# A change to a kernel

A Trainium2 kernel in raw Bass. Each change is traced through the code before it is run; then its result is given, and at the end why.

## The inputs

From the reference program:

~~~python
D_MODEL = 1024
BATCH = 1
SEQ = 512
DEPTH = 1
CTX_LEN = 256
GRID_W = 64
N_MIXERS = 3
ALPHA = (2 * DEPTH) ** 0.25
BETA = (8 * DEPTH) ** -0.25
LN_EPS = 1e-6
RMS_EPS = 1e-6
N_MOD = 6
FFN_HIDDEN = -(-8 * D_MODEL // (3 * 256)) * 256
POOL_WINDOWS = (2, 4, 8, 16)
N_POOL_GROUPS = len(POOL_WINDOWS)
POOL_GROUP_DIM = D_MODEL // N_POOL_GROUPS
HGRN_HEAD_DIM = 128
HGRN_HEADS = D_MODEL // HGRN_HEAD_DIM
HGRN_CHUNK = 64
NA_HEAD_DIM = 64
NA_HEADS = D_MODEL // NA_HEAD_DIM
NA_ROWS = 8
NA_COLS = 16
NA_QBLOCK = 16
NA_KBAND = 32
N_POOL_LAYERS = len(range(0, DEPTH, N_MIXERS))
N_HGRN_LAYERS = len(range(1, DEPTH, N_MIXERS))
N_NA_LAYERS = len(range(2, DEPTH, N_MIXERS))
DEPTH_2 = 2
N_MIXERS_2 = 2
N_MLA_LAYERS = (DEPTH_2 + 1) // N_MIXERS_2
N_HYENA_LAYERS = DEPTH_2 // N_MIXERS_2
MLA_HEADS = 8
QK_NOPE_DIM = 128
QK_ROPE_DIM = 64
V_HEAD_DIM = 128
Q_LORA_RANK = 384
KV_LORA_RANK = 256
MLA_IN_DIM = Q_LORA_RANK + KV_LORA_RANK + QK_ROPE_DIM
ROPE_THETA = 10000.0
def setup_inputs(seed=0):
    out = dict(first_inputs(seed))
    for name, value in second_inputs(seed + 1).items():
        if name != "x":
            out[name + "_2"] = value
    return out
def setup_inputs(seed=0):
    import zlib
    import numpy as np
    out = dict(_drawn_inputs(seed))
    spreads = {}
    factors = {'pool_scale': 8.0,
     'mla_g_q_2': 8.0,
     'mla_g_kv_2': 8.0,
     'hy_freq_2': 3.381,
     'ln2_g_2': 2.762,
     'hy_d_bias_2': 2.853,
     'ln2_b_2': 5.025}
    for name, (base, spread) in spreads.items():
        noise = np.random.default_rng([zlib.crc32(name.encode()), seed]).standard_normal(out[name].shape)
        drawn = base * np.exp(spread * noise) if base else spread * noise
        out[name] = __import__('jax').numpy.asarray(drawn.astype(out[name].dtype))
    for name, factor in factors.items():
        out[name] = (out[name] * factor).astype(out[name].dtype)
    return out
~~~

## The kernel

This version passes the check below. Parts that the changes do not touch are left out, as marked.

~~~python
import math
from contextlib import ExitStack
import numpy as np
import concourse.bass as bass
from concourse import mybir
F32 = mybir.dt.float32
F32R = mybir.dt.float32r
I32 = mybir.dt.int32
ACT = mybir.ActivationFunctionType
ALU = mybir.AluOpType
AX_X = mybir.AxisListType.X
P = 128
T = 512
D = 1024
KD = D // P
FF = 2816
KF = FF // P
# ... lines 18 to 20 left out
KQ, KKV = RQ // P, RKV // P
# ... lines 22 to 24 left out
ALPHA_1 = 2.0 ** 0.25
ALPHA_2 = 4.0 ** 0.25
EPS_1, EPS_2, EPS_RMS = 1e-6, 1e-5, 1e-6
# ... lines 28 to 49 left out
FIRST_CHUNK = {}
_at = 0
for _name, _n in STREAM:
    FIRST_CHUNK[_name] = _at
    _at += _n
N_CHUNKS = _at
FFNS = (("up_1", "down_1", None), ("up_2", "down_2", "conv0"), ("up_3", "down_3", "conv1"))
class Signals:
    def __init__(self, new):
        self.w_landed = [new("w_landed_even"), new("w_landed_odd")]
        self.w_hi = new("w_hi")
        self.w_lo = new("w_lo")
        self.w_used = new("w_used")
        self.params_in = new("params_in")
# ... lines 64 to 74 left out
        self.dve_self = new("dve_self")
# ... lines 76 to 82 stand in the diff
        self.sin_arg = new("sin_arg")
# ... lines 84 to 88 left out
        self.taps = new("taps")
        self.decayed = new("decayed")
        self.flt_hi = new("flt_hi")
        self.flt_lo = new("flt_lo")
        self.spectrum = new("spectrum")
        self.odd_copied = new("odd_copied")
# ... lines 95 to 98 left out
        self.diff = new("diff")
# ... lines 100 to 104 left out
        self.x_ready = new("x_ready")
        self.x_sum = new("x_sum")
        self.ln_mean = new("ln_mean")
        self.ln_centred = new("ln_centred")
        self.ln_square = new("ln_square")
        self.sq_added = new("sq_added")
        self.y_sum = new("y_sum")
        self.ln_shift = new("ln_shift")
        self.ln_turned = new("ln_turned")
        self.ln_stat = new("ln_stat")
        self.ln_power = new("ln_power")
        self.ln_rstd = new("ln_rstd")
        self.ln_scaled = new("ln_scaled")
        self.ln_hi = new("ln_hi")
        self.ln_lo = new("ln_lo")
        self.ln_scaled_x = new("ln_scaled_x")
        self.ln_keep = new("ln_keep")
# ... lines 122 to 159 left out
        self.turned = new("turned")
# ... lines 161 to 177 left out
        self.odd_part = new("odd_part")
# ... lines 179 to 191 left out
class Place:
    def __init__(self, nc, at):
        self.nc, self.at = nc, at
    def __call__(self, name, shape, dt=F32):
        t = self.nc.alloc_sbuf_tensor_at(name, shape, dt, offset=self.at)
        self.at += -(-4 * math.prod(shape[1:]) // 64) * 64
        return t
class Buffers:
    def __init__(self, nc, ctx):
        self.ps = ctx.enter_context(nc.psum_tensor("ps", [P, 8, 512], F32))
        low = -(-nc.sbuf_base // 64) * 64
        sb = Place(nc, low)
        self.X = sb("x_residual", [P, KD, T])
        self.AH = sb("act_hi", [P, KD, T], F32R)
        self.AL = sb("act_lo", [P, KD, T], F32R)
        self.WR = sb("w_raw", [P, 2, CHUNK])
        self.WH = sb("w_hi", [P, 2, CHUNK], F32R)
        self.WL = sb("w_lo", [P, 2, CHUNK], F32R)
        self.w_slots = [(self.WH[:, i, :], self.WL[:, i, :]) for i in range(2)]
        self.PV = sb("params", [P, N_PARAMS])
        self.MOD = sb("mod_x", [P, 48])
        self.AFF = sb("affine", [P, 7, 2, KD])
        self.ident = sb("identity", [P, P])
        self.mean_w = sb("mean_weights", [P, P])
        self.lead_w = sb("lead_weights", [P, P])
        self.ones = sb("ones", [P, 1])
        self.stat = sb("stat", [P, 4, 4])
# ... lines 219 to 221 left out
        sb = Place(nc, norm_at)
        self.sq = sb("n_squares", [P, 4, T])
        self.sq_sum = sb("n_sum_of_squares", [P, T])
        self.val = sb("n_values", [P, KD, T])
        stage_at = sb.at
        sb = Place(nc, stage_at)
# ... lines 228 to 233 left out
        sb = Place(nc, stage_at + 14 * 4 * T)
        for e in range(2):
            self.w_slots.append(tuple(sb(f"w_{part}_extra{e}", [P, CHUNK], F32R)[:, :] for part in ("hi", "lo")))
        sb = Place(nc, norm_at)
# ... lines 238 to 240 left out
        sb = Place(nc, stage_at)
        self.MW = sb("mod_ring", [P, 3, D])
        self.c_row = sb("silu_c_row", [P, D])
        self.fw1 = sb("fw1", [HY_EMB, HY_W])
        self.fws = sb("fw23_bias_freq", [HY_W, 2 * HY_W + 4])
        self.fsd = sb("fw_out_sum_diff", [P, 2, 2, D])
        self.decay = sb("decay", [P, 4, T])
        self.flt = sb("filter_taps", [P, 4, T])
# ... lines 249 to 261 stand in the diff
        self.fwo = self.val[0:HY_W, :, :].rearrange("p (o d h) t -> p o d (h t)", o=2, d=2)
        self.tabr = self.WR[:, :, :].rearrange("p s (b m) -> p (s b) m", m=P)
        self.tabh, self.tabl = (t[:, 4:8, :].rearrange("p k (b m) -> p (k b) m", m=P) for t in (self.AH, self.AL))
        sb = Place(nc, norm_at)
        self.QH = sb("q_hi", [P, 6, T], F32R)
        self.QL = sb("q_lo", [P, 6, T], F32R)
        sb.at = max(sb.at, stage_at)
# ... lines 269 to 290 left out
        sb = Place(nc, heads_at)
# ... lines 292 to 294 left out
        sb = Place(nc, norm_at)
# ... lines 296 to 298 left out
        sb.at = max(sb.at, stage_at)
# ... lines 300 to 305 left out
        sb = Place(nc, y_at)
# ... lines 307 to 321 left out
        at, n = PARAMS[name]
        assert k < n
        return self.PV[:, at + k:at + k + 1]
    def par_all(self, name):
        at, n = PARAMS[name]
        return self.PV[:, at:at + n]
    def mod(self, i):
        return self.MOD[:, 8 * i:8 * i + 8]
    def norms(self):
        AFF, par_all = self.AFF, self.par_all
        return (
# ... lines 333 to 335 left out
            (EPS_2, (par_all("f_g0"), par_all("f_b0")), (ALPHA_2, AFF[:, 5, 1, :])),
            (EPS_2, (par_all("a_g1"), par_all("a_b1")), (ALPHA_2, AFF[:, 6, 1, :])),
# ... lines 338 to 346 stand in the diff
BAND_KIND = (0, 1, 1, 2)
TAP_ORDER = (2, 3, 0, 1)
# ... lines 349 to 356 stand in the diff
def unit_parts(v):
# ... lines 358 to 361 left out
    slots, last, at = [], [0, 0], 0
# ... lines 363 to 375 left out
def mod_place(t):
    ring = sum(t >= first for first in MOD_RINGS[1:])
    uses, slot = divmod(t - MOD_RINGS[ring], MOD_SLOTS[ring])
    return ring, slot, uses
# ... lines 380 to 382 left out
    def mark(self, instruction):
        instruction.then_inc(self.sem, 1)
        self.n += 1
        return self.n
def tensor_program(PE, B, S):
    ps, AH, AL = B.ps, B.AH, B.AL
    def mm3(o, lh, ll, rh, rl, start, stop, **kw):
        PE.matmul(o, lh, rh, start=start, stop=False, **kw)
        PE.matmul(o, lh, rl, start=False, stop=False, **kw)
        return PE.matmul(o, ll, rh, start=False, stop=stop, **kw)
    def chunk(c):
        PE.wait_ge(S.w_lo, c + 1)
        return [part.rearrange("p (b m) -> p b m", m=P) for part in B.weights(c)]
    def linear(c, bank, rh, rl):
        wh, wl = chunk(c)
# ... lines 398 to 416 stand in the diff
            PE.wait_ge(S.ln_lo, 8 * i + k + 1)
            for m, (wh, wl) in enumerate(blocks):
                ins = mm3(ps[:, m, :], wh[:, k, :], wl[:, k, :], AH[:, k, :], AL[:, k, :], k == 0, k == KD - 1)
                if k == KD - 1:
                    ins.then_inc(S.w_used, 1)
    def taps(v):
        n, order, kind = unit_parts(v)
        for at, q in enumerate(TAP_ORDER):
            if v:
                PE.wait_ge(S.decayed, 4 * v - 3 + at)
            PE.matmul(ps[:, q, :], B.hidn[:, q * P:(q + 1) * P], B.fsd[:, kind, order, n * 512:(n + 1) * 512],
                      start=True, stop=True).then_inc(S.taps, 1)
    def transform(v, group):
        f, parity = DFT_GROUPS[group]
        kind = v % 2
        bank = 5 if parity else 4 + 2 * f
        if group == 0:
            PE.wait_ge(S.bfly, 4 * v) if v else None
        if group == 3:
            PE.wait_ge(S.odd_copied, 2 * v + 1)
        for k in range(2):
            b = dft_block(kind, parity, k, f)
            q = 2 * parity + k
            PE.wait_ge(S.flt_lo, 4 * v + TAP_ORDER.index(q) + 1)
# ... lines 441 to 446 stand in the diff
        for k in range(KD):
            if k == 1:
                PE.wait_ge(S.odd_copied, 4)
# ... lines 450 to 456 left out
    def pool_linear(cc, v):
        wh, wl = chunk(cc)
        for m in range(4):
# ... lines 460 to 472 left out
            if m == 3:
                ins.then_inc(S.w_used, 1)
            else:
                ins.then_inc(S.pool_done, 1)
    def first_norm_mean():
        for k in range(KD):
# ... lines 479 to 493 stand in the diff
        PE.wait_ge(S.consts_made, 6)
        for layer in range(2):
            PE.wait_ge(S.hid, layer + 1)
            PE.matmul(ps[0:HY_W, 0, :], B.fws[:, layer * HY_W:(layer + 1) * HY_W], B.hidn[0:HY_W, :],
                      start=True, stop=True).then_inc(S.mlp, 1)
        PE.wait_ge(S.hid, 3)
# ... lines 500 to 537 stand in the diff
        PE.wait_ge(S.x_sum, i)
        PE.matmul(ps[:, 6, :], B.lead_w[:, :], B.x_sum[:, :], start=True, stop=True).then_inc(S.ln_mean, 1)
    def keep_busy(c, n):
        high, _ = B.weights(c)
        for _ in range(n):
            PE.matmul(ps[:, 2, :], high[:, 0:P], high[:, 0:T], start=True, stop=True)
    def norm(i):
        follows = AFTER_NORM[i]
        if follows is not None:
            c = FIRST_CHUNK[follows]
            chunk(c)
            PE.wait_ge(S.x_ready, 8 * i + 3)
            keep_busy(c, 6)
# ... lines 551 to 561 stand in the diff
        for m in range(first, KD):
            wh, wl = chunk(FIRST_CHUNK[name] + m)
            if m in (4, 5):
                PE.wait_ge(S.x_ready, 8 * i + m - 3)
# ... lines 566 to 570 left out
            ins.then_inc(S.w_used, 1)
    def ffn(f, i):
# ... lines 573 to 593 stand in the diff
                    PE.wait_ge(S.hidden, j - 1)
                else:
                    PE.wait_ge(S.cv_done, 44 * layer + 2 * (j - 2) + 2)
            linear(base + 2 * j + 1, 2 * u + 1, AH, AL)
        base = FIRST_CHUNK[down]
        after = i + 1
# ... lines 600 to 617 left out
        base = FIRST_CHUNK["mla_in"]
# ... lines 619 to 642 left out
        base = FIRST_CHUNK["mla_heads"]
# ... lines 644 to 751 left out
        base = FIRST_CHUNK["hy_in"]
# ... lines 753 to 853 left out
        base = FIRST_CHUNK["hy_out"]
        blocks = [chunk(base), chunk(base + 1)]
        for low in (0, 4):
# ... lines 857 to 883 left out
def scalar_program(SC, B, S):
    ps, X, AH = B.ps, B.X, B.AH
    def w_hi(c):
        if c >= N_CHUNKS:
            return
        if WEIGHT_SLOTS[c][1]:
            SC.wait_ge(S.w_used, WEIGHT_SLOTS[c][1])
        SC.wait_ge(S.w_landed[c % 2], 16 * (c // 2 + 1))
        SC.activation(B.weights(c)[0], B.WR[:, c % 2, :], ACT.Copy).then_inc(S.w_hi, 1)
    def start():
# ... lines 894 to 902 left out
        for layer in range(3):
# ... lines 904 to 910 left out
        def filter_hi(v):
            for at, q in enumerate(TAP_ORDER):
                SC.wait_ge(S.decayed, 4 * v + at + 1)
                if v:
                    SC.wait_ge(S.spectrum, 4 * v - (1 if q < 2 else 0))
                SC.activation(B.flh[:, q, :], B.flt[:, q, :], ACT.Copy).then_inc(S.flt_hi, 1)
        def odd_part(v, f):
            SC.wait_ge(S.spectrum, 4 * v + (1, 4)[f])
            if v:
                SC.wait_ge(S.bfly, 4 * v)
            SC.activation(B.odd[:, f, :], ps[:, 5, :], ACT.Copy).then_inc(S.odd_copied, 1)
        def diff_whole(k):
            SC.wait_ge(S.diff, k + 1)
            SC.activation(B.hx[:, k, :], B.hx[:, k, :], ACT.Identity,
                          bias=B.MOD[:, k:k + 1]).then_inc(S.diff_whole, 1)
        def diff_hi(k):
            SC.wait_ge(S.diff_whole, k + 1)
# ... lines 928 to 934 stand in the diff
                SC.wait_ge(S.affine, 1)
                SC.wait_ge(S.fw_sums, 2)
                for k in range(KD):
                    SC.activation(B.hx[:, k, :], X[:, k, :], ACT.Identity, bias=B.MOD[:, k:k + 1],
                                  scale=B.AFF[:, 0, 0, k:k + 1]).then_inc(S.pool_in, 1)
# ... lines 940 to 947 left out
            if v == 2:
                for k in range(4, KD):
# ... lines 950 to 1005 stand in the diff
        base = FIRST_CHUNK[up]
        def first(j):
            c, u = base + 2 * j, j % 2
            SC.wait_ge(S.w_used, c + 1)
            if conv is None:
                if j >= 2:
                    SC.wait_ge(S.hidden, j - 1)
                SC.activation(B.CG[:, u, :], ps[:, 2 * u, :], ACT.Silu).then_inc(S.gate, 1)
            else:
                if j >= 2:
                    SC.wait_ge(S.hidden, KF * f + j - 1)
                SC.activation(B.CA[:, u, :], ps[:, 2 * u, :], ACT.Copy,
                              scale=B.par(conv, 3 * j + 1)).then_inc(S.cv_mid, 1)
        def second(j):
            c, u = base + 2 * j + 1, j % 2
            if conv is None:
                return
            SC.wait_ge(S.w_used, c + 1)
            SC.activation(B.CG[:, u, :], ps[:, 2 * u + 1, :], ACT.Copy,
# ... lines 1025 to 1043 stand in the diff
            first(j)
        second(KF - 1)
        base = FIRST_CHUNK[down]
# ... lines 1047 to 1055 left out
    def out_linear(name, i, first=0):
        base = FIRST_CHUNK[name]
# ... lines 1058 to 1064 left out
        base = FIRST_CHUNK["mla_in"]
# ... lines 1066 to 1091 left out
        base = FIRST_CHUNK["mla_heads"]
# ... lines 1093 to 1151 left out
    def hyena():
        base = FIRST_CHUNK["hy_in"]
        def mid(m):
# ... lines 1155 to 1157 left out
            SC.activation(B.U[:, m, :], ps[:, branch_bank(m), :], ACT.Copy,
                          scale=B.par("hy_short", 3 * m + 1)).then_inc(S.branch_mid, 1)
        def split_and_mid(low, high):
            for m in range(low, high):
                if m < 2:
                    w_hi(base + m + 4)
                elif m >= 4:
                    w_hi(base + m + 2)
                mid(m)
# ... lines 1167 to 1173 stand in the diff
            for q in (2 * part, 2 * part + 1):
# ... lines 1175 to 1249 left out
        for m in range(8):
# ... lines 1251 to 1257 stand in the diff
    norm(2)
# ... lines 1259 to 1265 left out
def gpsimd_program(GP, B, S):
    own = Chain(S.pool_self)
    def w_lo(c):
        GP.wait_ge(S.w_hi, c + 1)
        high, low = B.weights(c)
        GP.tensor_tensor(low, B.WR[:, c % 2, :], f32(high),
                         ALU.subtract).then_inc(S.w_lo, 1)
    def w_los(name, skip=0):
        n = dict(STREAM)[name]
        for c in range(FIRST_CHUNK[name] + skip, FIRST_CHUNK[name] + n):
            w_lo(c)
    def power(row):
        return GP.tensor_tensor(B.stat[:, row + 1, :], B.stat[:, row, :], B.minus_half[:, :], ALU.pow)
    def start():
# ... lines 1280 to 1282 left out
        def filter_lo(v):
            for at, q in enumerate(TAP_ORDER):
                GP.wait_ge(S.flt_hi, 4 * v + at + 1)
                GP.tensor_tensor(B.fll[:, q, :], B.flt[:, q, :], f32(B.flh[:, q, :]),
                                 ALU.subtract).then_inc(S.flt_lo, 1)
        def pool_lo(cc):
            for a in range(4):
                k = 4 * cc + a
# ... lines 1291 to 1297 stand in the diff
                pool_lo(0)
# ... lines 1299 to 1310 stand in the diff
        power(0).then_inc(S.ln_power, 1)
        if late:
            w_lo(FIRST_CHUNK[AFTER_NORM[i]] + 2)
# ... lines 1314 to 1320 stand in the diff
            w_lo(follows)
    def attention():
        base = FIRST_CHUNK["mla_in"]
# ... lines 1324 to 1334 left out
        base = FIRST_CHUNK["hy_in"]
# ... lines 1336 to 1396 left out
def vector_program(VE, B, S):
    ps, X, AH, AL = B.ps, B.X, B.AH, B.AL
    own = Chain(S.dve_self)
    def after(t):
        VE.wait_ge(S.dve_self, t)
    def reduced(arg, turns):
        after(own.mark(VE.tensor_scalar(turns, arg, INV_2PI, ROUND, ALU.mult, ALU.add)))
        after(own.mark(VE.tensor_scalar(turns, turns, ROUND, None, ALU.subtract)))
        for part in (PI2_A, PI2_B, PI2_C):
# ... lines 1406 to 1411 stand in the diff
        VE.memset(B.mean_w[:, :], 1.0 / D).then_inc(S.consts_made, 1)
        VE.memset(B.lead_w[:, :], 1.0 / (LEAD * P)).then_inc(S.consts_made, 1)
# ... lines 1414 to 1455 stand in the diff
            arg = B.flt[0:HY_W, 0, :]
            at = 2 * HY_W
# ... lines 1458 to 1463 stand in the diff
                VE.tensor_tensor(B.fsd[0:HY_W, layer, :, :], B.fwo[:, :, 0], B.fwo[:, :, 1],
                                 (ALU.add, ALU.subtract)[layer]).then_inc(S.fw_sums, 1)
            VE.wait_ge(S.silu_c, 1)
            mod_tiles(*((0, 1), (1, 3), (3, 6))[layer])
        def decays(v):
            VE.wait_ge(S.decay_in[v // 4], 16)
            for at, q in enumerate(TAP_ORDER):
                VE.wait_ge(S.taps, 4 * v + at + 1)
                if v:
                    VE.wait_ge(S.flt_lo, 4 * v - 3 + at)
                else:
                    VE.wait_ge(S.hid, 3)
                VE.tensor_tensor(B.flt[:, q, :], ps[:, q, :], B.decay[:, q, :], ALU.mult).then_inc(S.decayed, 1)
        def butterfly(v):
            kind = v % 2
            for f in range(2):
                VE.wait_ge(S.odd_copied, 2 * v + f + 1)
                VE.wait_ge(S.spectrum, 4 * v + (2, 3)[f])
                if v >= 2:
                    VE.wait_ge(S.spec_out[kind], 32 * (v // 2))
                VE.tensor_tensor(B.kspec[:, f, 2 * kind, :], ps[:, 4 + 2 * f, :], B.odd[:, f, :],
                                 ALU.add).then_inc(S.bfly, 1)
                VE.tensor_tensor(B.kspec[:, f, 2 * kind + 1, :], ps[:, 4 + 2 * f, :], B.odd[:, f, :],
# ... lines 1487 to 1493 stand in the diff
            decays(v + 1)
            mod_tiles(middle, high)
# ... lines 1496 to 1503 left out
            elif v in (2, 3):
                cc = v - 2
                for m in range(4 * cc, 4 * cc + 4):
                    if m % 4 == 3:
                        VE.wait_ge(S.w_used, cc + 1)
                    else:
                        VE.wait_ge(S.pool_done, 3 * cc + m % 4 + 1)
# ... lines 1511 to 1523 stand in the diff
        var, d2, sums = B.stat[:, 0, :], B.stat[:, 1, :], B.stat[:, 2:4, :].rearrange("p a b -> p (a b)")
# ... lines 1525 to 1527 left out
        if i:
# ... lines 1529 to 1533 left out
            VE.scalar_tensor_tensor(out=var, in0=B.stat[:, 2, :], scalar=eps, in1=d2, op0=ALU.add,
                                    op1=ALU.subtract).then_inc(S.ln_stat, 1)
            for k in range(1, 5):
                marks[k] = shifted(k)
# ... lines 1538 to 1544 stand in the diff
            VE.scalar_tensor_tensor(out=AL[:, k, :], in0=B.val[:, k, :], scalar=bias[:, k:k + 1],
                                    in1=f32(AH[:, k, :]), op0=ALU.add, op1=ALU.subtract).then_inc(S.ln_lo, 1)
# ... lines 1547 to 1564 left out
    def gather(i, done, banks, factor=None):
        def add(m):
            VE.wait_ge(*done(m))
            return VE.scalar_tensor_tensor(out=X[:, m, :], in0=ps[:, banks[m], :],
                                           scalar=1.0 if factor is None else factor[:, m:m + 1], in1=X[:, m, :],
                                           op0=ALU.mult, op1=ALU.add).then_inc(S.x_ready, 1)
# ... lines 1571 to 1577 stand in the diff
        for m in range(LEAD):
            add(m)
# ... lines 1580 to 1609 left out
        after(own.mark(VE.scalar_tensor_tensor(out=dst[:, 1:T], in0=ps[:, bank, 0:T - 1], scalar=B.par(name, k),
                                               in1=dst[:, 1:T], op0=ALU.mult, op1=ALU.add)))
        return VE.scalar_tensor_tensor(out=dst[:, 0:T - 1], in0=ps[:, bank, 1:T], scalar=B.par(name, k + 2),
                                       in1=dst[:, 0:T - 1], op0=ALU.mult, op1=ALU.add)
    def ffn(f, i):
        up, down, conv = FFNS[f]
        layer = f - 1
        base = FIRST_CHUNK[up]
        def first(j):
            if conv is None:
                return
            VE.wait_ge(S.cv_mid, 44 * layer + 2 * j + 1)
            conv_taps(B.CA[:, j % 2, :], 2 * (j % 2), conv, 3 * j).then_inc(S.cv_done, 1)
# ... lines 1623 to 1640 left out
        first(0)
# ... lines 1642 to 1647 stand in the diff
        gather(i, lambda m: (S.w_used, FIRST_CHUNK[name] + m + 1), OUT_BANKS)
# ... lines 1649 to 1656 left out
        after(own.mark(VE.scalar_tensor_tensor(out=B.turns, in0=angle, scalar=-1.0, in1=angle,
                                               op0=ALU.mult, op1=ALU.max)))
# ... lines 1659 to 1912 left out
def sync_program(SP, B, S, a, out):
    def fetch(c):
        if c >= 2:
            SP.wait_ge(S.w_lo, c - 1)
        SP.dma_start(B.WR[:, c % 2, :], a["w_stream"][c]).then_inc(S.w_landed[c % 2], 16)
    def fetches(low, high):
        for c in range(low, high):
            fetch(c)
    def modulation(low, high):
        for t in range(low, min(high, 48)):
            ring, slot, uses = mod_place(t)
            if uses:
                SP.wait_ge(S.mod_used, t + 1 - MOD_SLOTS[ring])
            elif ring == 1:
                SP.wait_ge(S.mod_used, (10, 15, 16)[slot])
            elif ring == 2 and slot < 3:
# ... lines 1929 to 1934 stand in the diff
        for f in range(2):
            SP.wait_ge(S.bfly, 4 * v + 2 * f + 2)
            SP.dma_start(a["spectra"][order, n, f, :, 2 * kind:2 * kind + 2, :],
                         B.kspec[:, f, 2 * kind:2 * kind + 2, :]).then_inc(S.spec_out[kind], 16)
# ... lines 1939 to 1946 stand in the diff
    SP.dma_start(B.x_tok[:, :, :], a["x_tokens"]).then_inc(S.x_tok_in, 16)
    modulation(17, 19)
    SP.wait_ge(S.dft_lo, 1)
# ... lines 1950 to 1965 stand in the diff
    SP.dma_start(B.posi, a["positions"].broadcast_to([P, T])).then_inc(S.rope_in, 16)
    base_h = FIRST_CHUNK["hy_in"]
# ... lines 1968 to 2014 left out
        S = Signals(lambda name: ctx.enter_context(nc.semaphore("s_" + name)))
        B = Buffers(nc, ctx)
        B.a = a
# ... lines 2018 to 2065 left out
def columns(v):
    return np.asarray(v).reshape(-1, P).T
# ... lines 2068 to 2071 left out
    blocks = w.reshape(KF, P, KD, P).transpose(2, 0, 1, 3).reshape(KF, KD, P, P)
# ... lines 2073 to 2110 left out
def taps(w):
    return w.reshape(3, -1, P).transpose(2, 1, 0).reshape(P, -1)
# ... lines 2113 to 2122 left out
    for layer in range(2):
# ... lines 2124 to 2156 left out
~~~

## The check

Each version is built for the chip and then run in the instruction-level simulator with its race detector on. The run must end, and the outputs must be finite and agree with the reference within bounds. A version can fail by a data race, a semaphore race, a deadlock, NaN or inf, wrong values, a read of memory that it has not written, or a refusal by the build. The simulator fills memory that was never written with NaN and refuses most reads of bytes that still belong to an earlier tile.

## Change 1, to the kernel above

~~~diff
--- before.py
+++ after.py
@@ -76,7 +76,8 @@
         self.act_self = new("act_self")
         self.pool_self = new("pool_self")
         self.silu_c = new("silu_c")
-        self.mod_in = [[new(f"mod_in{ring}_{i}") for i in range(n)] for ring, n in enumerate(MOD_SLOTS)]
+        self.mod_in = [[new(f"mod_in{ring}_{i}") for i in range(n)] for ring, n in enumerate(MOD_SLOTS[:3])]
+        self.mod_in.append(self.mod_in[0])
         self.mod_used = new("mod_used")
         self.affine = new("affine")
         self.mlp = new("mlp")
@@ -249,13 +250,17 @@
         odd_at = sb.at
         self.odd = sb("odd_spectrum", [P, 2, T])
         self.kspec = sb("filter_spectra", [P, 2, 4, T])
+        filter_at = sb.at
         self.flh = sb("filter_taps_hi", [P, 4, T], F32R)
         self.fll = sb("filter_taps_lo", [P, 4, T], F32R)
         self.x_tok = sb("x_tokens", [P, 4, D])
+        assert sb.at <= nc.sbuf_usable_end
         own, shared = [self.MW[:, i, :] for i in range(3)], [self.x_tok[:, i, :] for i in range(4)]
         turned = own[2:] + own[:2]
-        self.mod_slots = (own + shared, turned, turned + shared)
-        assert sb.at <= nc.sbuf_usable_end
+        sb = Place(nc, filter_at)
+        self.mod_late = sb("mod_ring_late", [P, 4, D])
+        late = [self.mod_late[:, i, :] for i in range(4)]
+        self.mod_slots = (own + shared, turned, turned + shared, late)
         sb = Place(nc, odd_at)
         self.zt = sb("positions_features", [HY_EMB, T])
         self.red = sb("sin_turns", [HY_W, T])
@@ -338,9 +343,10 @@
             (EPS_2, None, (par_all("f_g1"), par_all("f_b1"))),
         )
 MOD_ORDER = (1, 0, 2, 3, 4, 5)
-MOD_BATCHES = (10, 16, 22, 28, 34, 40, 45, 48, 48)
-MOD_SLOTS = (7, 3, 7)
-MOD_RINGS = (0, 16, 22, 48)
+MOD_BATCHES = (10, 16, 22, 28, 34, 40)
+MOD_LATE = 40
+MOD_SLOTS = (7, 3, 7, 4)
+MOD_RINGS = (0, 16, 22, MOD_LATE, 48)
 MOD_READS = (16, 24, 40, 48)
 BAND = P + 2 * PAD
 BAND_AT = (0, P - PAD, 2 * P - PAD, T - BAND)
@@ -349,8 +355,9 @@
 LEAD = 5
 AFTER_NORM = ("up_1", "mla_in", "up_2", "hy_in", "up_3", None)
 OUT_BANKS = (0, 1, 2, 3, 0, 1, 4, 5)
+RSTD_BANKS = (7, 3, 3, 3, 3, 3)
 POOL_BANKS = (7, 5) * 4
-EXTRA = {FIRST_CHUNK[name] + 2 + e: e for name in AFTER_NORM[1:5] for e in range(2)}
+EXTRA = {FIRST_CHUNK[name] + 2 + e: e for name in AFTER_NORM[:5] for e in range(2)}
 DFT_GROUPS = ((0, 1), (0, 0), (1, 0), (1, 1))
 def f32(ap):
     return ap.bitcast(F32)
@@ -398,19 +405,6 @@
         for k in range(KD):
             ins = mm3(ps[:, bank, :], wh[:, k, :], wl[:, k, :], rh[:, k, :], rl[:, k, :], k == 0, k == KD - 1)
         ins.then_inc(S.w_used, 1)
-    def two_behind_norm(c, i):
-        blocks = [chunk(c), chunk(c + 1)]
-        behind = 3
-        for k in range(KD + behind):
-            for bank, at in ((0, k), (1, k - behind)):
-                if 0 <= at < KD:
-                    wh, wl = blocks[bank]
-                    if bank == 0:
-                        PE.wait_ge(S.ln_lo, 8 * i + at + 1)
-                    ins = mm3(ps[:, bank, :], wh[:, at, :], wl[:, at, :], AH[:, at, :], AL[:, at, :],
-                              at == 0, at == KD - 1)
-                    if at == KD - 1:
-                        ins.then_inc(S.w_used, 1)
     def three_with_norm(c, i):
         blocks = [chunk(c + m) for m in range(3)]
         for k in range(KD):
@@ -441,6 +435,9 @@
             ins = mm3(ps[:, bank, :], B.tabh[:, b, :], B.tabl[:, b, :], B.flh[:, q, :], B.fll[:, q, :],
                       k == 0, k == 1)
         ins.then_inc(S.spectrum, 1)
+    def unit(v):
+        for group in range(4):
+            transform(v, group)
     def pool_windows():
         PE.wait_ge(S.x_tok_in, 16)
         PE.wait_ge(S.band_in, 16)
@@ -479,15 +476,6 @@
             PE.wait_ge(S.x_ready, k + 1)
             ins = PE.matmul(ps[:, 7, :], B.mean_w[:, :], B.X[:, k, :], start=(k == 0), stop=(k == KD - 1))
         ins.then_inc(S.ln_mean, 1)
-    def first_norm_squares(v):
-        PE.wait_ge(S.odd_copied, 2 * v + 2)
-        for k in range(KD):
-            PE.wait_ge(S.ln_square, k + 1)
-            square = B.sq[:, k, :] if k < 4 else B.val[:, k, :]
-            for q in range(4):
-                ins = PE.matmul(ps[:, 5, q:q + 1], square[:, q * P:(q + 1) * P], B.mean_w[:, 0:1],
-                                start=(k == 0 and q == 0), stop=False, skip_group_check=True)
-        ins.then_inc(S.ln_turned, 1)
     def start():
         PE.wait_ge(S.hy_small_in, 48)
         PE.matmul(ps[0:HY_W, 0, :], B.fw1[:, :], B.zt[:, :], start=True, stop=True).then_inc(S.mlp, 1)
@@ -500,38 +488,40 @@
         PE.wait_ge(S.fw_sums, 2)
         PE.wait_ge(S.skip_in, 16)
         taps(0)
-        for v in range(8):
-            if v < 7:
-                taps(v + 1)
-            for group in range(4):
-                if group == 0:
-                    if v == 2:
-                        PE.wait_ge(S.diff, 8)
-                    elif v in (3, 4):
-                        PE.wait_ge(S.x_ready, 4 * v - 8)
-                    elif v == 6:
-                        PE.wait_ge(S.ln_stat, 1)
-                transform(v, group)
+        for v in range(4):
+            taps(v + 1)
+            if v == 2:
+                PE.wait_ge(S.diff, 8)
+            elif v == 3:
+                PE.wait_ge(S.x_ready, 4)
+            unit(v)
             if v == 1:
                 pool_windows()
             elif v in (2, 3):
                 pool_linear(v - 2, v)
-            elif v == 4:
-                first_norm_mean()
-            elif v == 5:
-                first_norm_squares(v)
-            elif v == 6:
-                PE.wait_ge(S.decayed, 32)
-                inverse_rows_of(0, 3)
+        taps(5)
+        first_norm_mean()
+        PE.wait_ge(S.x_ready, 8)
+        unit(4)
+        taps(6)
+        unit(5)
+        PE.wait_ge(S.ln_centred, 8)
+        PE.wait_ge(S.sq_added, 7)
+        columns(0, B.sq_sum, True).then_inc(S.ln_turned, 1)
+        taps(7)
+        unit(6)
+        inverse_rows_of(0)
+        unit(7)
+        PE.wait_ge(S.decayed, 32)
     def columns(slot, data, start):
         for q in range(4):
             ins = PE.matmul(ps[:, 7, 4 * slot + q:4 * slot + q + 1], data[:, q * P:(q + 1) * P], B.mean_w[:, 0:1],
                             start=(start and q == 0), stop=False, skip_group_check=True)
         return ins
-    def inverse_rows_of(i, bank):
+    def inverse_rows_of(i):
         PE.wait_ge(S.ln_power, i + 1)
         for q in range(4):
-            ins = PE.matmul(ps[:, bank, q * P:(q + 1) * P], B.stat[:, 1, q:q + 1].broadcast_to([P, P]),
+            ins = PE.matmul(ps[:, RSTD_BANKS[i], q * P:(q + 1) * P], B.stat[:, 1, q:q + 1].broadcast_to([P, P]),
                             B.ident[:, :], start=True, stop=True, skip_group_check=True)
         ins.then_inc(S.ln_rstd, 1)
     def leading_mean(i):
@@ -551,11 +541,11 @@
         PE.wait_ge(S.y_sum, i)
         PE.matmul(ps[:, 6, :], B.mean_w[:, :], B.x_sum[:, :], start=True, stop=True).then_inc(S.ln_shift, 1)
         columns(1, B.x_sum, True)
-        PE.wait_ge(S.sq_added, 7 * i)
+        PE.wait_ge(S.sq_added, 7 * i + 7)
         columns(0, B.sq_sum, False).then_inc(S.ln_turned, 1)
         if follows is not None:
             keep_busy(c, 8)
-        inverse_rows_of(i, 3)
+        inverse_rows_of(i)
         if follows is not None:
             keep_busy(c, 10)
     def out_linear(name, i, rh, rl, first=0):
@@ -573,21 +563,16 @@
         up, down, conv = FFNS[f]
         layer = f - 1
         base = FIRST_CHUNK[up]
-        if i:
-            three_with_norm(base, i)
-        else:
-            two_behind_norm(base, i)
+        three_with_norm(base, i)
         for j in range(1, KF):
             u = j % 2
             if j == 1:
                 PE.wait_ge(S.ln_scaled, 8 * i + 8)
-                if i == 0:
-                    PE.wait_ge(S.ln_scaled_x, 8)
             elif conv is None:
                 PE.wait_ge(S.gate, j - 1)
             else:
                 PE.wait_ge(S.cv_done, 44 * layer + 2 * (j - 2) + 1)
-            if not (i and j == 1):
+            if j > 1:
                 linear(base + 2 * j, 2 * u, AH, AL)
             if j >= 2:
                 if conv is None:
@@ -928,7 +913,7 @@
             if k >= 4:
                 SC.wait_ge(S.w_used, 1)
             SC.activation(AH[:, k % 4, :], B.hx[:, k, :], ACT.Copy).then_inc(S.diff_hi, 1)
-        for v in range(8):
+        for v in range(4):
             filter_hi(v)
             if v == 1:
                 SC.wait_ge(S.x_in, 16 * KD)
@@ -950,56 +935,72 @@
                     diff_whole(k)
                 for k in range(KD):
                     SC.activation(X[:, k, :], X[:, k, :], ACT.Copy, scale=ALPHA_1).then_inc(S.x_scaled, 1)
-            elif v == 5:
-                for k in range(KD):
-                    SC.wait_ge(S.ln_centred, k + 1)
-                    SC.activation(B.sq[:, k, :] if k < 4 else B.val[:, k, :], X[:, k, :],
-                                  ACT.Square).then_inc(S.ln_square, 1)
-            if v == 2:
                 for k in range(4, KD):
                     diff_hi(k)
-            elif v == 6:
-                w_hi(2)
-                w_hi(3)
+        def first_square(k):
+            SC.wait_ge(S.ln_centred, k + 1)
+            SC.activation(B.sq[:, k, :] if k < 4 else B.val[:, k, :], X[:, k, :], ACT.Square).then_inc(S.ln_square, 1)
+        def first_hi(k):
+            SC.wait_ge(S.ln_scaled, k + 1)
+            SC.activation(AH[:, k, :], B.val[:, k, :], ACT.Identity,
+                          bias=B.AFF[:, 1, 1, k:k + 1]).then_inc(S.ln_hi, 1)
+        filter_hi(4)
+        w_hi(2)
+        w_hi(3)
+        odd_part(4, 0)
+        for k in range(KD):
+            first_square(k)
+        odd_part(4, 1)
+        filter_hi(5)
+        odd_part(5, 0)
+        odd_part(5, 1)
+        filter_hi(6)
+        odd_part(6, 0)
+        SC.wait_ge(S.decayed, 32)
+        w_hi(4)
+        odd_part(6, 1)
+        filter_hi(7)
+        first_hi(0)
+        first_hi(1)
+        odd_part(7, 0)
+        first_hi(2)
+        first_hi(3)
+        odd_part(7, 1)
+        SC.wait_ge(S.flt_lo, 32)
+        w_hi(5)
+        SC.wait_ge(S.spectrum, 32)
+        for k in range(4, KD):
+            first_hi(k)
     def square(i, k):
         if k < LEAD:
             SC.wait_ge(S.ln_centred, KD + LEAD * (i - 1) + k + 1)
         else:
             SC.wait_ge(S.x_ready, 8 * i + k + 1)
         if k >= 4:
-            SC.wait_ge(S.sq_added, 7 * (i - 1) + max(k - 4, 1))
+            SC.wait_ge(S.sq_added, 7 * i + max(k - 4, 1))
         SC.activation(B.sq[:, k % 4, :], X[:, k, :], ACT.Square).then_inc(S.ln_square, 1)
     def norm(i):
         eps, to_a, keep = B.norms()[i]
-        if i:
-            square(i, 7)
-            if AFTER_NORM[i] is not None:
-                w_hi(FIRST_CHUNK[AFTER_NORM[i]] + 1)
-                w_hi(FIRST_CHUNK[AFTER_NORM[i]] + 2)
+        square(i, 7)
+        if AFTER_NORM[i] is not None:
+            w_hi(FIRST_CHUNK[AFTER_NORM[i]] + 1)
+            w_hi(FIRST_CHUNK[AFTER_NORM[i]] + 2)
         if to_a is None:
             for k in range(KD):
                 SC.wait_ge(S.ln_scaled, 8 * i + k + 1)
                 SC.activation(X[:, k, :], B.val[:, k, :], ACT.Identity,
                               bias=keep[1][:, k:k + 1]).then_inc(S.ln_keep, 1)
             return
-        own_gain = i == 0
         for k in range(KD + 1):
             if k < KD:
                 SC.wait_ge(S.ln_scaled, 8 * i + k + 1)
-                if i == 0 and k == 4:
-                    SC.wait_ge(S.spectrum, 32)
                 SC.activation(AH[:, k, :], B.val[:, k, :], ACT.Identity,
                               bias=to_a[1][:, k:k + 1]).then_inc(S.ln_hi, 1)
-            if i and k == 3:
+            if k == 3:
                 w_hi(FIRST_CHUNK[AFTER_NORM[i]] + 3)
-            if k and not own_gain:
+            if k:
                 SC.activation(X[:, k - 1, :], B.val[:, k - 1, :], ACT.Identity, scale=keep[0],
                               bias=keep[1][:, k - 1:k]).then_inc(S.ln_keep, 1)
-        if own_gain:
-            for k in range(KD):
-                SC.wait_ge(S.ln_scaled_x, k + 1)
-                SC.activation(X[:, k, :], X[:, k, :], ACT.Identity,
-                              bias=keep[1][:, k:k + 1]).then_inc(S.ln_keep, 1)
     def ffn(f):
         up, down, conv = FFNS[f]
         layer = f - 1
@@ -1025,19 +1026,20 @@
                           scale=B.par(conv, 3 * KF + 3 * j + 1)).then_inc(S.cv_mid, 1)
             SC.wait_ge(S.cv_done, 44 * layer + 2 * j + 2)
             SC.activation(B.CG[:, u, :], B.CG[:, u, :], ACT.Silu).then_inc(S.gate, 1)
-        if f:
-            w_hi(base + 4)
-            first(0)
-            w_hi(base + 5)
-            second(0)
-            first(1)
-            second(1)
-            w_hi(base + 6)
-            first(2)
-        else:
-            w_hi(base + 2)
-            first(0)
-        for j in range(3 if f else 1, KF):
+        w_hi(base + 4)
+        first(0)
+        w_hi(base + 5)
+        if f == 0:
+            for k in range(KD):
+                SC.wait_ge(S.ln_scaled_x, k + 1)
+                SC.activation(X[:, k, :], X[:, k, :], ACT.Identity,
+                              bias=B.AFF[:, 2, 1, k:k + 1]).then_inc(S.ln_keep, 1)
+        second(0)
+        first(1)
+        second(1)
+        w_hi(base + 6)
+        first(2)
+        for j in range(3, KF):
             w_hi(base + 2 * j + 1)
             second(j - 1)
             w_hi(base + 2 * j + 2)
@@ -1167,7 +1169,7 @@
         def table_hi(t):
             SC.wait_ge(S.tables_in[t], 16)
             if t == 0:
-                SC.wait_ge(S.sq_added, 21)
+                SC.wait_ge(S.sq_added, 28)
             SC.activation((B.FH, B.IH)[t][:, :, :].rearrange("p a b -> p (a b)"), B.raw_tabs[:, 1 - t, :],
                           ACT.Copy).then_inc(S.tables_hi, 1)
         def z_hi(half, part):
@@ -1251,7 +1253,6 @@
             out_hi(m)
         out_linear("hy_out", 4, 1)
     start()
-    norm(0)
     ffn(0)
     norm(1)
     attention()
@@ -1291,7 +1292,7 @@
                 GP.wait_ge(S.diff_hi, k + 1)
                 GP.tensor_tensor(B.AL[:, a, :], B.hx[:, k, :], f32(B.AH[:, a, :]),
                                  ALU.subtract).then_inc(S.diff_lo, 1)
-        for v in range(8):
+        for v in range(5):
             filter_lo(v)
             if v == 2:
                 w_lo(0)
@@ -1299,12 +1300,17 @@
                 w_lo(1)
             elif v == 3:
                 pool_lo(1)
-            elif v == 6:
-                norm(0)
-                w_lo(2)
-                w_lo(3)
+        w_lo(2)
+        w_lo(3)
+        filter_lo(5)
+        filter_lo(6)
+        GP.wait_ge(S.ln_stat, 1)
+        power(0).then_inc(S.ln_power, 1)
+        w_lo(4)
+        filter_lo(7)
+        w_lo(5)
     def norm(i):
-        late = i and AFTER_NORM[i] is not None
+        late = AFTER_NORM[i] is not None
         if late:
             w_lo(FIRST_CHUNK[AFTER_NORM[i]] + 1)
         GP.wait_ge(S.ln_stat, i + 1)
@@ -1314,7 +1320,7 @@
             w_lo(FIRST_CHUNK[AFTER_NORM[i]] + 3)
     def ffn(f):
         up, down, _ = FFNS[f]
-        w_los(up, 4 if f else 2)
+        w_los(up, 4)
         w_los(down)
         follows = FIRST_CHUNK[down] + KF
         if follows < N_CHUNKS:
@@ -1406,6 +1412,46 @@
             after(own.mark(VE.scalar_tensor_tensor(out=arg, in0=turns, scalar=-part, in1=arg,
                                                    op0=ALU.mult, op1=ALU.add)))
         return VE.tensor_scalar(arg, arg, PI_LOW, -PI_LOW, ALU.min, ALU.max)
+    AFF, par_all = B.AFF, B.par_all
+    def mod_tile(t):
+        m = 8 * MOD_ORDER[t // 8] + t % 8
+        ring, slot, uses = mod_place(t)
+        src = B.mod_slots[ring][slot]
+        if ring == 3:
+            uses += 3 if slot < MOD_RINGS[1] % MOD_SLOTS[0] else 2
+        VE.wait_ge(S.mod_in[ring][slot], 16 * (uses + 1))
+        VE.tensor_tensor_reduce(out=src, in0=src, in1=B.c_row[:, :], scale=1.0, scalar=0.0, op0=ALU.mult,
+                                op1=ALU.add, accum_out=B.MOD[:, m:m + 1]).then_inc(S.mod_used, 1)
+    def mod_read(step):
+        low, high = ((0,) + MOD_READS)[step], MOD_READS[step]
+        VE.wait_ge(S.mod_used, high)
+        VE.wait_ge(S.params_in, 16)
+        after(own.n)
+        for a in range(low // 8, high // 8):
+            g = MOD_ORDER[a]
+            own.mark(VE.tensor_tensor(B.mod(g), B.mod(g), par_all("mod_b")[:, 8 * g:8 * g + 8], ALU.add))
+        after(own.n)
+        if step == 0:
+            VE.tensor_scalar(AFF[:, 0, 0, :], B.mod(1), 1.0, None, ALU.add).then_inc(S.affine, 1)
+        elif step == 1:
+            own.mark(VE.tensor_tensor(AFF[:, 0, 1, :], B.mod(2), par_all("pool_scale"), ALU.mult))
+        elif step == 2:
+            after(own.mark(VE.tensor_scalar(AFF[:, 1, 1, :], B.mod(4), 1.0, None, ALU.add)))
+            own.mark(VE.tensor_tensor(AFF[:, 1, 0, :], par_all("ln_g0"), AFF[:, 1, 1, :], ALU.mult))
+            after(own.mark(VE.tensor_tensor(AFF[:, 1, 1, :], par_all("ln_b0"), AFF[:, 1, 1, :], ALU.mult)))
+            own.mark(VE.tensor_tensor(AFF[:, 1, 1, :], AFF[:, 1, 1, :], B.mod(3), ALU.add))
+        after(own.n)
+    def kept_rows():
+        VE.wait_ge(S.params_in, 16)
+        own.mark(VE.tensor_scalar(AFF[:, 2, 0, :], par_all("ln_g0"), ALPHA_1, None, ALU.mult))
+        for row, b, alpha in ((2, "ln_b0", ALPHA_1), (3, "ln_b1", ALPHA_2), (4, "a_b0", ALPHA_2),
+                              (5, "f_b0", ALPHA_2), (6, "a_b1", ALPHA_2)):
+            own.mark(VE.tensor_scalar(AFF[:, row, 1, :], par_all(b), alpha, None, ALU.mult))
+    def mod_tiles(low, high):
+        for t in range(low, high):
+            mod_tile(t)
+            if t + 1 in MOD_READS:
+                mod_read(MOD_READS.index(t + 1))
     def start():
         VE.memset(B.ones[:, :], 1.0).then_inc(S.consts_made, 1)
         VE.memset(B.minus_half[:, :], -0.5).then_inc(S.consts_made, 1)
@@ -1414,42 +1460,6 @@
         VE.memset(B.hidn[:, :], 0.0).then_inc(S.consts_made, 1)
         VE.wait_ge(S.consts_made, 5)
         VE.memset(B.hidn[HY_W:HY_W + 1, 0:1], 1.0).then_inc(S.consts_made, 1)
-        AFF, par_all = B.AFF, B.par_all
-        def mod_tile(t):
-            m = 8 * MOD_ORDER[t // 8] + t % 8
-            ring, slot, uses = mod_place(t)
-            src = B.mod_slots[ring][slot]
-            VE.wait_ge(S.mod_in[ring][slot], 16 * (uses + 1))
-            VE.tensor_tensor_reduce(out=src, in0=src, in1=B.c_row[:, :], scale=1.0, scalar=0.0, op0=ALU.mult,
-                                    op1=ALU.add, accum_out=B.MOD[:, m:m + 1]).then_inc(S.mod_used, 1)
-        def mod_read(step):
-            low, high = ((0,) + MOD_READS)[step], MOD_READS[step]
-            VE.wait_ge(S.mod_used, high)
-            VE.wait_ge(S.params_in, 16)
-            after(own.n)
-            for a in range(low // 8, high // 8):
-                g = MOD_ORDER[a]
-                own.mark(VE.tensor_tensor(B.mod(g), B.mod(g), par_all("mod_b")[:, 8 * g:8 * g + 8], ALU.add))
-            after(own.n)
-            if step == 0:
-                VE.tensor_scalar(AFF[:, 0, 0, :], B.mod(1), 1.0, None, ALU.add).then_inc(S.affine, 1)
-            elif step == 1:
-                own.mark(VE.tensor_tensor(AFF[:, 0, 1, :], B.mod(2), par_all("pool_scale"), ALU.mult))
-            elif step == 2:
-                own.mark(VE.tensor_scalar(AFF[:, 2, 0, :], par_all("ln_g0"), ALPHA_1, None, ALU.mult))
-                for row, b, alpha in ((2, "ln_b0", ALPHA_1), (3, "ln_b1", ALPHA_2), (4, "a_b0", ALPHA_2),
-                                      (5, "f_b0", ALPHA_2), (6, "a_b1", ALPHA_2)):
-                    own.mark(VE.tensor_scalar(AFF[:, row, 1, :], par_all(b), alpha, None, ALU.mult))
-                after(own.mark(VE.tensor_scalar(AFF[:, 1, 1, :], B.mod(4), 1.0, None, ALU.add)))
-                own.mark(VE.tensor_tensor(AFF[:, 1, 0, :], par_all("ln_g0"), AFF[:, 1, 1, :], ALU.mult))
-                after(own.mark(VE.tensor_tensor(AFF[:, 1, 1, :], par_all("ln_b0"), AFF[:, 1, 1, :], ALU.mult)))
-                own.mark(VE.tensor_tensor(AFF[:, 1, 1, :], AFF[:, 1, 1, :], B.mod(3), ALU.add))
-            after(own.n)
-        def mod_tiles(low, high):
-            for t in range(low, high):
-                mod_tile(t)
-                if t + 1 in MOD_READS:
-                    mod_read(MOD_READS.index(t + 1))
         VE.wait_ge(S.hy_small_in, 48)
         for layer in range(3):
             VE.wait_ge(S.mlp, layer + 1)
@@ -1458,6 +1468,8 @@
             after(own.mark(VE.tensor_scalar(arg, ps[0:HY_W, 0, :], B.fws[:, at + layer:at + layer + 1],
                                             B.fws[:, at + 3:at + 4], ALU.add, ALU.mult)))
             reduced(arg, B.red[:, :]).then_inc(S.sin_arg, 1)
+            if layer == 0:
+                kept_rows()
             if layer < 2:
                 VE.wait_ge(S.fw_out_in, 16)
                 VE.wait_ge(S.fsd_cleared, 1)
@@ -1487,7 +1499,7 @@
                                  ALU.subtract).then_inc(S.bfly, 1)
         decays(0)
         mod_tiles(6, MOD_BATCHES[0])
-        for v in range(7):
+        for v in range(4):
             low, high = MOD_BATCHES[v], MOD_BATCHES[v + 1]
             middle = min(low + 3, high)
             mod_tiles(low, middle)
@@ -1511,13 +1523,26 @@
                     VE.wait_ge(S.x_scaled, m + 1)
                     VE.scalar_tensor_tensor(out=X[:, m, :], in0=ps[:, POOL_BANKS[m], :], scalar=AFF[:, 0, 1, m:m + 1],
                                             in1=X[:, m, :], op0=ALU.mult, op1=ALU.add).then_inc(S.x_ready, 1)
-            elif v == 4:
-                VE.wait_ge(S.ln_mean, 1)
-                for k in range(KD):
-                    VE.tensor_tensor(X[:, k, :], X[:, k, :], ps[:, 7, :], ALU.subtract).then_inc(S.ln_centred, 1)
-            elif v == 5:
-                VE.wait_ge(S.ln_turned, 1)
-                VE.tensor_scalar(B.stat[:, 0, :], ps[:, 5, 0:4], EPS_1, None, ALU.add).then_inc(S.ln_stat, 1)
+        low, high = MOD_BATCHES[4:]
+        mod_tiles(low, low + 3)
+        decays(5)
+        mod_tiles(low + 3, high)
+        VE.wait_ge(S.ln_mean, 1)
+        for k in range(KD):
+            VE.tensor_tensor(X[:, k, :], X[:, k, :], ps[:, 7, :], ALU.subtract).then_inc(S.ln_centred, 1)
+        butterfly(4)
+        decays(6)
+        for k in range(1, KD):
+            VE.wait_ge(S.ln_square, k + 1)
+            if k > 1:
+                VE.wait_ge(S.sq_added, k - 1)
+            VE.tensor_tensor(B.sq_sum[:, :], B.sq[:, 0, :] if k == 1 else B.sq_sum[:, :],
+                             B.sq[:, k, :] if k < 4 else B.val[:, k, :], ALU.add).then_inc(S.sq_added, 1)
+        butterfly(5)
+        VE.wait_ge(S.ln_turned, 1)
+        VE.tensor_scalar(B.stat[:, 0, :], ps[:, 7, 0:4], EPS_1, None, ALU.add).then_inc(S.ln_stat, 1)
+        decays(7)
+        butterfly(6)
         norm(0, lambda: butterfly(7))
     def norm(i, amid=None):
         eps, to_a, keep = B.norms()[i]
@@ -1538,7 +1563,7 @@
         VE.wait_ge(S.ln_rstd, i + 1)
         gain, bias = to_a if to_a is not None else keep
         def scaled(k, columns, dst):
-            return VE.scalar_tensor_tensor(out=dst, in0=X[:, k, :], scalar=columns[:, k:k + 1], in1=ps[:, 3, :],
+            return VE.scalar_tensor_tensor(out=dst, in0=X[:, k, :], scalar=columns[:, k:k + 1], in1=ps[:, RSTD_BANKS[i], :],
                                            op0=ALU.mult, op1=ALU.mult)
         def low(k):
             VE.wait_ge(S.ln_hi, 8 * i + k + 1)
@@ -1571,7 +1596,7 @@
         def add_square(k):
             VE.wait_ge(S.ln_square, 8 * i + k + 1)
             if k > 1:
-                VE.wait_ge(S.sq_added, 7 * (i - 1) + k - 1)
+                VE.wait_ge(S.sq_added, 7 * i + k - 1)
             VE.tensor_tensor(B.sq_sum[:, :], B.sq[:, 0, :] if k == 1 else B.sq_sum[:, :], B.sq[:, k % 4, :],
                              ALU.add).then_inc(S.sq_added, 1)
         VE.wait_ge(S.ln_keep, 8 * i)
@@ -1642,6 +1667,8 @@
         for j in range(1, KF):
             second(j - 1)
             first(j)
+            if f == 0 and j <= 4:
+                mod_tiles(MOD_LATE + 2 * (j - 1), MOD_LATE + 2 * j)
         second(KF - 1)
         gather(i + 1, lambda m: down_tile(S, f, m), (4, 5) * 4, B.mod(5) if f == 0 else None)
     def out_linear(name, i):
@@ -1929,6 +1956,8 @@
                 SP.wait_ge(S.mod_used, 20 + slot)
             elif ring == 2:
                 SP.wait_ge(S.pooled, 8)
+            elif ring == 3:
+                SP.wait_ge(S.spectrum, 32)
             SP.dma_start(B.mod_slots[ring][slot], a["mod_t"][t]).then_inc(S.mod_in[ring][slot], 16)
     def spectrum_out(v):
         n, order, kind = unit_parts(v)
@@ -1939,8 +1968,8 @@
     for dst, name in ((B.zt, "hy_z"), (B.fw1, "hy_fw1"), (B.fws, "hy_small")):
         SP.dma_start(dst[:, :], a[name]).then_inc(S.hy_small_in, 16)
     SP.dma_start(B.c_row[:, :], a["c_row"].broadcast_to([P, D])).then_inc(S.row_in, 16)
+    SP.dma_start(B.PV[:, :], a["params"]).then_inc(S.params_in, 16)
     modulation(0, 7)
-    SP.dma_start(B.PV[:, :], a["params"]).then_inc(S.params_in, 16)
     SP.dma_start(B.ident[:, :], a["identity"]).then_inc(S.ident_in, 16)
     modulation(7, 17)
     SP.wait_ge(S.mod_used, 14)
@@ -1950,16 +1979,25 @@
     fetch(0)
     fetch(1)
     for v in range(8):
-        modulation(*((19, 19), (19, 25), (25, 34), (34, 40), (40, 46), (46, 48), (48, 48), (48, 48))[v])
+        if 1 <= v < 4:
+            modulation(*((19, 25), (25, 34), (34, 40))[v - 1])
         spectrum_out(v)
         if v == 2:
             SP.wait_ge(S.decayed, 16)
             SP.dma_start(B.decay[:, :, :], a["decay"][1]).then_inc(S.decay_in[1], 16)
-        if v == 4:
-            fetch(2)
-            fetch(3)
+        elif v == 3:
+            fetches(2, 4)
+        elif v == 5:
+            fetches(4, 6)
+        elif v == 6:
+            modulation(MOD_LATE, MOD_LATE + 4)
+            fetches(6, 8)
+    fetch(8)
+    modulation(MOD_LATE + 4, MOD_LATE + 6)
+    fetches(9, 11)
+    modulation(MOD_LATE + 6, 48)
     base = FIRST_CHUNK["mla_in"]
-    fetches(4, base + 4)
+    fetches(11, base + 4)
     SP.wait_ge(S.ln_shift, 1)
     SP.dma_start(B.swap[:, :], a["rope_swap"]).then_inc(S.rope_in, 16)
     SP.dma_start(B.rc[:, :], a["rope_consts"]).then_inc(S.rope_in, 16)
~~~

### Trace

1. Hunks in order.
- `Signals`: `mod_in[3]` aliases `mod_in[0]`.
- `Buffers`: `mod_late` [P,4,D] is placed over `flh`/`fll`.
- Constants: ring 3 for tiles 40..47, `RSTD_BANKS`, `EXTRA` extended to `up_1`.
- PE: `two_behind_norm` and `first_norm_squares` removed; new start order; banks 7 and 5; `inverse_rows_of` without a bank argument; `sq_added` targets plus 7; `three_with_norm` for all FFNs.
- ACT: start unrolled after v=3; `first_square`, `first_hi`, `w_hi(2..5)` in start; norm 0 path and FFN head changed; `table_hi` waits for 28.
- GP: `filter_lo(5..7)`, `w_lo(2..5)` and `power` reordered.
- VE: mod helpers hoisted, `kept_rows`, first-norm squares summed in `sq_sum`, mod tiles inside `ffn(0)`.
- SP: params earlier, fetches moved, late modulation.

2. Aliased semaphores. Ring 0 has 16 tiles on 7 slots: slots 0 and 1 receive 3 loads, slots 2 and 3 receive 2. `uses += 3 if slot < 2 else 2` matches 16 % 7 = 2. Tile 40 waits for 64, tile 42 for 48, tile 44 for 80, and the last, tile 47, for 64. SP reloads tile 44 only at `mod_used` 41, which tile 40 gives, so two loads of one slot are never in flight together. The counts close.

3. `mod_late` takes 4·1024·4 = 16384 bytes, exactly `flh` plus `fll` (8192 each). Its first loads wait for `spectrum` 32, the last reads by the transforms, which themselves follow the last `flt_lo`. No growth in space. Whether FFN buffers lie over `c_row` is in lines left out.

4. Extra weight slots for chunks 4 and 5 (`up_1` starts at 2 after two pool chunks). Taking CHUNK as 8·128 and HY_W as 64, offsets from `stage_at` are: `fsd` 17216..33600, `decay` to 41792, `flt` to 49984; extras run 28672..45056. Could `w_hi(4)` overwrite `fsd` still in use? ACT waits for `decayed` 32, which follows `taps` 32, the last read of `fsd`, and is the last read of `decay`. `w_lo(5)` lands on `flt` planes 0 and 1, but `w_hi(5)` waited for `flt_lo` 32, and `w_lo(5)` waits for `w_hi` 6. Both close.

5. Do fetches and splits cycle? `fetch(4)` follows `spectrum_out(5)` (`bfly` 24) and waits for `w_lo` 3; `fetch(5)` waits for `w_lo` 4. GP gives both before `filter_lo(5)`, from `w_hi(2)`, `w_hi(3)`, which need `fetch(2)`, `fetch(3)` after `bfly` 16. `w_hi(4)` needs `decayed` 32: VE reaches `decays(7)` after `ln_turned`, PE having issued `columns` and then `taps(7)` before `unit(6)`. `decays(7)` needs `flt_lo` 28, given by `filter_lo(6)` ahead of GP's `ln_stat` wait. No cycle there.

6. ACT's `first_hi(3)` stands before `odd_part(7, 1)`, so `butterfly(7)` needs `ln_scaled` 4 to come first. Where `norm` calls `amid` is in lines left out. PE can reach the work: `ln_rstd` comes before `unit(7)`, whose group 0 needs `bfly` 28 from `butterfly(6)`, issued before VE's `norm(0)`. Open only through the hidden placement.

7. Bank 7 in the first norm. `POOL_BANKS = (7, 5) * 4`, so pool outputs m = 0, 2, 4, 6 use bank 7. VE reads output 6 with `in0=ps[:, POOL_BANKS[m], :]` and its increment makes `x_ready` 7. PE now runs `unit(3)`, `pool_linear(1, 3)`, `taps(5)`, `first_norm_mean()`, and only then `PE.wait_ge(S.x_ready, 8)`.

8. What does the mean's first matmul wait for? For k=0, `PE.wait_ge(S.x_ready, k + 1)` asks only for 1, met in unit 2's pool work. It then issues `PE.matmul(ps[:, 7, :], ..., start=(k == 0), ...)`. The wait for 7 comes at k=6 and 8 at k=7, after six and seven writes to that bank. The old order put `x_ready` 4·4−8 = 8 in front of `transform(4, 0)`, hence in front of the mean. The moved wait no longer protects the first write.

9. Could `taps(5)` supply the missing order? It waits for `decayed` 4·5−3+at = 17..20. Those are increments of `decays(4)`, issued by VE in loop v=3 before the pool additions of outputs 4..7; `decays(5)` stands after the loop. So 20 does not imply that output 6 was read. Could `pool_linear` supply it? Its waits lie in lines left out. Reusing bank 7 for output 6 calls for `x_ready` 5, and reusing bank 5 for output 7 calls for 6; neither needs 7. `unit(3)` waited for only 4. `pool_done` runs PE to VE, the wrong direction.

10. Therefore PE's overwrite of bank 7 and VE's read of output 6 are unordered on the printed lines. A late VE read would use mean partials as pool output; simultaneous access is also a bank collision. The Trainium skill's PSUM page says that TensorE and VectorE on one bank and quadrant at once raise an error, with no arbitration. PE queue order says nothing about VE.

11. Other PSUM places. `columns(0, ...)` into bank 7 waits for `ln_centred` 8, after all reads of the mean. `inverse_rows_of(0)` overwrites the statistic after `ln_power` 1, which follows VE's read through `ln_stat`. FFN banks 0..2 follow `decayed` 32. Bank 5 for unit 4 is protected by `x_ready` 8. These close.

12. Squares and FFN. The first norm adds k=1..7, giving `sq_added` 7; norm 1 then ends at 14 = 7·1+7 and norm 3 at 28, matching `table_hi`. The sum waits on `ln_square` k+1 each time and on its own earlier addition. `three_with_norm(2, 0)` uses chunks 2, 3, 4; j=1 then does only chunk 5 into bank 3, which norm 0 no longer occupies. `MOD` group 5 completes at tile 47 in j=4, long before `gather`.

13. The riskiest ordering is the first mean write in bank 7 against VE's read of pool output 6. It precedes the possible `amid` deadlock of step 6. The forecast is a data race reported by the detector, with doubt left for a stronger wait inside the hidden part of `pool_linear`.

Verdict before the run: it fails with a data race (chance of passing: 24 in 100).

### Result

The version failed with a data race.

~~~text
PsumBankConflict: PSUM bank conflict (core 0): DVE READ(ps) and the earlier PE WRITE(ps) both use PSUM bank 7, partitions 0-31, and nothing orders them: the earlier instruction is PE instruction #206 and engine DVE is only synchronized with PE instructions through #193.
Prior Instruction I-1162 :  PE Matmult wait:S[s_x_ready]>=3 out=[dt.float32@ps_set+3584:[[4096, 128], [1, 512]]] in=[dt.float32@x_residual_49_set+1024:[[4096, 128], [1, 512]], dt.float32@mean_weights_59_set:[[128, 128], [1, 128]]] start_tensor_calc=False stop_tensor_calc=False tile_size=(128, 128) tile_position=(0, 0) 
Current Instruction I-12555 : DVE TensorScalarPtr wait:S[s_x_scaled]>=7 out=[dt.float32@x_residual_49_set+3072:[[4096, 128], [1, 512]]] in=[dt.float32@ps_set+3584:[[4096, 128], [1, 512]], dt.float32@affine_57_set+14:[[112, 128], [1, 1]], dt.float32@x_residual_49_set+3072:[[4096, 128], [1, 512]]] op0=AluOpType.mult reverse0=False op1=AluOpType.add reverse1=False apply_transpose=False is_tensor_scalar_addr=False is_scalar_tensor_tensor=True is_tensor_tensor_scan=False negate_second_output=False  update:S[s_x_ready]++1
~~~

## Trying a fix

Steps 7 to 10 found this fault. PE #206, waiting for `s_x_ready` 3, is the mean matmul at k=2 into bank 7; the DVE read waiting for `s_x_scaled` 7 is pool output 6. The wait for 8 must precede `first_norm_mean()`.

~~~diff
--- before.py
+++ after.py
@@ -501,6 +501,6 @@
                 pool_linear(v - 2, v)
         taps(5)
+        PE.wait_ge(S.x_ready, 8)
         first_norm_mean()
-        PE.wait_ge(S.x_ready, 8)
         unit(4)
         taps(6)
~~~

A count of 8 implies that VE has read outputs 6 and 7, so the mean may overwrite bank 7 and `unit(4)` bank 5. VE's additions need only earlier work from PE, so no cycle arises, and no count or space total changes. The remaining risk is a second fault behind this one: the hidden place of `amid` against `first_hi(3)`, or left-out buffers lying over `c_row` or the late ring. Chance of passing: 77 in 100.

The patched version passed the check.

The run confirms that no write of the mean now overtakes the read of output 6; the patched version was not run on a chip. The patch cures the race but adds more order than needed. "The wait for 8 must precede `first_norm_mean()`" is false: 7 covers bank 7, and k=7 asks for 8 itself. Given up is the overlap of the matmuls for k=0 to 6 with the addition of output 7.

## Why change 1 failed

The rule, from the Trainium skill's PSUM page and the message, is that two engines on one bank and quadrant need an order between them. Before the change, the wait for `x_ready` 8 in front of `transform(4, 0)` also stood in front of the mean and gave that order. An earlier overwrite would give VE mean partials. On a chip the read can return wrong data and the collision can raise an error (not run).

The trace in hindsight. The forecast of the trace was right. Step 8 decided it, and step 9 removed the remaining printed cover. Step 4 assumed CHUNK 1024 and HY_W 64. Step 6 rested on where the hidden part of `norm` calls `amid`; the patched version leaves that order as it was and ends, so the possible deadlock is no fault in the check. The doubt about a stronger wait inside `pool_linear` is settled by the message: nothing orders the pair, and DVE is synchronized with PE only through #193, likely output 6's own matmul.

To carry over. When a wait is moved past a block on the engine that writes a PSUM bank, check that the block's first write, not only its last, is ordered after the other engine's earlier reads in that bank and quadrant. Waits that count the block's inputs need not cover the bank it writes.
